# A change to a kernel

A Trainium2 kernel in raw Bass. Each change is traced through the code before it is run; then its result is given, and at the end why.

## The inputs

From the reference program:

~~~python
D_MODEL = 1024
BATCH = 1
SEQ = 256
DEPTH = 1
CHUNK = 64
EPS = 1e-6
D_CONV = D_MODEL
CONV_K = 31
SSM_EXPAND = 2
D_INNER = SSM_EXPAND * D_MODEL
SSM_HEADDIM = 64
SSM_HEADS = D_INNER // SSM_HEADDIM
SSM_GROUPS = 4
SSM_HPG = SSM_HEADS // SSM_GROUPS
SSM_STATE = 128
SSM_CONV_K = 4
N_BRANCHES = 2
IN_GLU = 2 * D_CONV
IN_Z = D_INNER
IN_XBC = D_INNER + 2 * SSM_GROUPS * SSM_STATE
IN_DT = SSM_HEADS
IN_GATE = N_BRANCHES * D_MODEL
D_IN_PROJ = IN_GLU + IN_Z + IN_XBC + IN_DT + IN_GATE
MOE_GROUPS = 8
MOE_EXPERTS_PER_GROUP = 8
N_EXPERTS = MOE_GROUPS * MOE_EXPERTS_PER_GROUP
MOE_TOP_K = 2
D_FF_EXPERT = D_MODEL // 2
MOE_BLOCK = 128
DEPTH_2 = 2
MLA_HEADS = 8
MLA_NOPE = 64
MLA_ROPE = 32
MLA_QK = MLA_NOPE + MLA_ROPE
MLA_V = 64
MLA_Q_RANK = 384
MLA_KV_RANK = 256
ROPE_BASE = 10000.0
Q_BLOCK = 128
GLA_HEADS = 4
GLA_DK = 64
GLA_DV = 128
GLA_GATE_RANK = 16
GLA_TAU = 16.0
GLA_CHUNK = 64
S5_CH = 512
S5_GROUP = 16
S5_GROUPS = S5_CH // S5_GROUP
S5_STATE = 64
def setup_inputs(seed=0):
    out = dict(first_inputs(seed))
    for name, value in second_inputs(seed + 1).items():
        if name != "x":
            out[name + "_2"] = value
    return out
def setup_inputs(seed=0):
    import zlib
    import numpy as np
    out = dict(_drawn_inputs(seed))
    spreads = {}
    factors = {'norm1_g': 7.474,
     'cv_dw_b': 8.0,
     'cv_ln_g': 8.0,
     'cv_ln_b': 8.0,
     'ssm_conv_b': 8.0,
     'd_skip': 99.575,
     'ssm_norm_g': 8.0,
     'b_grp': 8.0,
     'b_er': 7.026,
     'norm1_g_2': 2.864,
     'mla_q_norm_g_2': 8.0,
     'mla_kv_norm_g_2': 8.0,
     'mla_q_head_g_2': 8.0,
     'mla_k_head_g_2': 8.0,
     'gla_b_gate_2': 2.951,
     'gla_out_g_2': 5.898,
     's5_lam_re_2': 64.0,
     's5_lam_im_2': 16.573,
     's5_b_re_2': 31.744,
     's5_b_im_2': 31.768,
     's5_c_re_2': 32.36,
     's5_c_im_2': 32.544,
     's5_log_dt_2': 21.202,
     's5_b_glu_2': 58.622,
     'gate_b_2': 8.0,
     'norm2_g_2': 4.143}
    for name, (base, spread) in spreads.items():
        noise = np.random.default_rng([zlib.crc32(name.encode()), seed]).standard_normal(out[name].shape)
        drawn = base * np.exp(spread * noise) if base else spread * noise
        out[name] = jnp.asarray(drawn.astype(out[name].dtype))
    for name, factor in factors.items():
        out[name] = (out[name] * factor).astype(out[name].dtype)
    return out
~~~

## The kernel

This version passes the check below. Parts that the changes do not touch are left out, as marked.

~~~python
from contextlib import ExitStack
import numpy as np
import concourse.bass as bass
from concourse import mybir
F32 = mybir.dt.float32
I32 = mybir.dt.int32
U32 = mybir.dt.uint32
F32R = mybir.dt.float32r
ALU = mybir.AluOpType
ACT = mybir.ActivationFunctionType
AX = mybir.AxisListType
D = 1024
T = 256
NK = D // 128
NSLOT = 6
NBLK = 80
NEAR = 8
NMORE = NBLK - NEAR
BLKROWS = 32
TAPS = 5
NEXP = 64
EPS = 1e-6
ROUND = 12582912.0
TWO_PI = 6.283185307179586
C1 = 6.28125
C2 = 1.93500518798828125e-3
C3 = 3.0199159819e-7
PAR = [("c", 8), ("bada", 48), ("n1g", 8), ("cw", 248), ("cb", 8), ("lng", 8), ("lnb", 8), ("sw", 96), ("sb", 24),
       ("dtb", 1), ("alog", 1), ("dsk", 16), ("sng", 16), ("n2g", 8), ("fg", 8)]
for _l in range(2):
    PAR += [(f"{_n}{_l}", _w) for _n, _w in (
        ("n1g", 8), ("qng", 3), ("kvg", 2), ("glab", 2), ("gog", 1), ("lre", 16), ("lim", 16), ("ldt", 16),
        ("s5d", 4), ("s5bg", 4), ("gateb", 24), ("n2g", 8))]
CONST = [("ident", 128), ("ones", 128), ("amask", 128), ("lmask", 128), ("before", 128), ("iota", 256), ("upto", 64),
         ("kthr", 8), ("shift", 1), ("m64", 64), ("first", 2), ("id32", 32), ("cos", 32), ("sin", 32)]
ROWS = [("brt", 72), ("qhg0", 96), ("khg0", 96), ("qhg1", 96), ("khg1", 96)]
def offsets(table):
    at, out = 0, {}
    for name, width in table:
        out[name] = (at, width)
        at += width
    return out, at
AFTER = {
    "mm_branch": ("ada_columns", 12), "mm_gate": ("ada_rows", 12), "mm_glu": ("cb", 4), "mm_in": ("cs_row", 16), "mm_inner": ("dt_turned", 1),
    "mm_intra": ("mean_sum", 1), "mm_ket": ("mixed", 32), "mm_kv": ("mm_a", 8), "mm_o": ("mm_b", 8), "mm_out": ("mm_dt", 1), "mm_outer": ("mm_f", 32),
    "mm_pt": ("mm_x", 24), "mm_spread": ("mm_rt", 2), "ginv": ("tail", 24), "mm_q": ("x_turned", 8),
    "mid_mean": ("neg", 2), "mid_inverse": ("dv", 2), "out_half": ("group_sum", 2), "demodulated": ("asg", 2), "expert12": ("par", 16), "expert13": ("x", 16), "expert14": ("const", 16), "ff_high": ("high", 16), "ff_low": ("low", 16), "mm_ff": ("mm_tail", 24),
    "angle": ("ada_row", 12), "eb": ("exp", 32), "exped": ("ln1p", 1), "gate_ln": ("n1", 8), "nh": ("silu_c", 1), "w_high": ("silu_c", 9), "gelu": ("silu_c", 23), "glu": ("sg", 8),
    "groot": ("uc_high", 8), "gsq": ("xa", 24), "head_root": ("xt", 24), "mg_high": ("yc_high", 8), "n_high": ("z_high", 8), "hid_high": ("zg", 32),
    "at": ("centred", 8), "bc": ("col", 1), "branch": ("conv", 24), "fraction": ("dt", 1), "gate_in": ("gt", 4),
    "gqk": ("mod", 12), "h_mid": ("mu", 1), "h_out": ("n1_scaled", 8), "head_sum": ("pads", 2), "hid_low": ("rest", 1), "hid_sq": ("taps", 8), "hid_sum": ("cs_parts", 1),
    "inner": ("ut", 8), "ket": ("uc_low", 8), "latent": ("uc_unit", 8), "mg": ("weighed", 32), "mg_low": ("xdt", 8), "n_low": ("y", 16),
    "n_mid": ("yc", 8), "neg_max": ("yc_low", 8), "oa": ("yz", 16), "ob": ("z_low", 8), "oc": ("zn", 16), "nl": ("eps", 2), "w_low": ("eps", 10), "outer": ("eps", 24),
}
class Line:
    def __init__(self, e, sem):
        self.e, self.sem, self.count, self.last = e, sem, {}, None
    def after(self, *results):
        for r in results:
            self.e.wait_ge(*r)
        if not results and self.last is not None:
            self.e.wait_ge(*self.last)
            self.last = None
        return self.e
    def done(self, ins, sem=None):
        sem = self.sem if sem is None else sem
        n = self.count[sem.name] = self.count.get(sem.name, 0) + 1
        ins.then_inc(sem, 1)
        self.last = (sem, n)
        return self.last
class Ring:
    def __init__(self, e, banks, named, emptied):
        self.e, self.banks, self.open, self.named, self.emptied = e, list(banks), set(), named, emptied
    def take(self, name):
        b = next(b for b in self.banks if b not in self.open)
        self.banks.remove(b)
        self.banks.append(b)
        self.open.add(b)
        self.named[name] = b
        if b in self.emptied:
            self.e.wait_ge(*self.emptied.pop(b))
        return b
    def until(self, b, sem, n):
        self.open.discard(b)
        self.emptied[b] = (sem, n)
class Kernel:
    def __init__(self, nc, ctx, a, out):
        self.nc, self.ctx, self.a, self.out = nc, ctx, a, out
        self.sems = {}
        self.pb = [ctx.enter_context(nc.psum_tensor(f"pb{i}", [128, 512], F32)) for i in range(8)]
        self.h = self.sb("h", [128, NK, T])
        po, pn = offsets(PAR)
        co, cn = offsets(CONST)
        ro, rn = offsets(ROWS)
        self.par_t, self.const_t, self.rows_t = self.sb("par", [128, pn]), self.sb("const", [128, cn]), self.sb("rows", [128, rn])
        self.par = lambda name: self.par_t[:, po[name][0]:po[name][0] + po[name][1]]
        self.con = lambda name: self.const_t[:, co[name][0]:co[name][0] + co[name][1]]
        self.row = lambda name: self.rows_t[:, ro[name][0]:ro[name][0] + ro[name][1]]
        self.mod = self.sb("mod", [128, 48])
        self.gain = self.sb("gain", [128, 16])
        self.misc = self.sb("misc", [128, 256])
        self.tab = self.sb("tab", [128, NMORE + 4], I32)
        with ExitStack() as first:
            self.ring = first.enter_context(nc.sbuf_tensor("ring", [128, NSLOT, 4096], F32))
            self.ar = first.enter_context(nc.sbuf_tensor("ar", [128, 93, 256], F32))
        self.raw = self.sb("raw", [128, 2, 4096], F32R)
        self.parts = self.sb("parts", [128, 4, 4096], F32R)
        self.act = self.sb("act", [128, 80, 256], F32R)
        self.eps = self.misc[:, 0:1]
        self.quarter = self.misc[:, 2:3]
        self.sc = self.misc[:, 8:16]
        self.shift = nc.dram_tensor("shift", (D,), F32, kind="Internal").ap()
        self.held, self.bank = {}, {}
    def sb(self, name, shape, dt=F32):
        return self.ctx.enter_context(self.nc.sbuf_tensor(name, shape, dt))
    def s(self, name):
        name = AFTER[name][0] if name in AFTER else name
        if name not in self.sems:
            self.sems[name] = self.ctx.enter_context(self.nc.semaphore(f"s_{name}"))
        return self.sems[name]
    def at(self, name, n):
        return self.s(name), AFTER[name][1] + n if name in AFTER else n
    def tiles(self, at, n):
        return self.ar[:, at:at + n, :]
    def flat(self, at, n):
        return self.ar[:, :, :].rearrange("p a b -> p (a b)")[:, at * 256:at * 256 + n]
    def scratch(self, at, n):
        return self.ring[:, :, :].rearrange("p s n -> p (s n)")[:, 4 * 4096 + at * 256:4 * 4096 + at * 256 + n]
    def slot(self, i, shape):
        n = 1
        for d in shape[1:]:
            n *= d
        dst = self.ring[0:shape[0], i, 0:n]
        return dst.rearrange("p (k n) -> p k n", k=shape[1]) if len(shape) == 3 else dst
    def turn(self, e, out, x, n=128):
        return e.transpose(out, x, self.con("ident")[0:n, 0:n])
    def group(self, e, out, pairs):
        for i, (l, r) in enumerate(pairs):
            ins = e.matmul(out, l, r, start=(i == 0), stop=(i == len(pairs) - 1))
        return ins
def w_tile(w, k0, k1, c0, c1):
    return w[128 * k0:128 * k1, c0:c1].rearrange("(k p) n -> p k n", p=128)
SQ = {"n1": 0, "y": 8, "ln": 24, "h": 32, "moe": 40, "in0": 48, "cq0": 56, "ckv0": 59, "mid0": 61, "in1": 69, "cq1": 77, "ckv1": 80,
      "mid1": 82}
ROOT = {"n1": 0, "y": 1, "ln": 5, "h": 6, "moe": 7, "in0": 8, "cq0": 9, "ckv0": 10, "in1": 11, "cq1": 12, "ckv1": 13}
SUMS = 7
def square(k, o, x, g):
    if g >= 2:
        o.e.wait_ge(*k.at("squared_sum", g - 1))
    o.done(o.after().activation(k.tiles(85 + g % 2, 1)[:, 0, :], x, ACT.Square), k.s("square"))
def token_sum(k, e, g, r, first, last):
    e.wait_ge(*k.at("square", g + 1))
    if first:
        e.wait_ge(*k.at("root", r))
    for tt in range(2):
        ins = e.matmul(k.pb[SUMS][:, tt:tt + 1], k.tiles(85 + g % 2, 1)[:, 0, 128 * tt:128 * tt + 128], k.con("ones")[:, 0:1],
                       start=(first and tt == 0), stop=(last and tt == 1))
    ins.then_inc(k.s("squared_sum"), 1)
def square_sum(k, e, g, r, first, last):
    e.wait_ge(*k.at("square", g + 1))
    if first and r:
        e.wait_ge(*k.at("root", r))
    e.matmul(k.pb[SUMS][:, 0:T], k.con("ones"), k.tiles(85 + g % 2, 1)[:, 0, :], start=first, stop=last).then_inc(k.s("squared_sum"), 1)
def root(k, o, r, end, width):
    o.e.wait_ge(*k.at("squared_sum", end))
    if r:
        o.e.wait_ge(*k.at("inverse", r))
    o.done(o.after().activation(k.tiles(87, 1)[:, 0, :], k.pb[SUMS][:, 0:T], ACT.Sqrt, scale=1.0 / width, bias=k.eps), k.s("root"))
def inverse_square(k, o, l):
    o.e.wait_ge(*k.at("squared_sum", SQ[f"mid{l}"] + 8))
    inv = k.tiles(88, 1)[:, 0, :]
    o.done(o.after().tensor_scalar(inv, k.pb[SUMS][:, 0:T], 1.0 / D, k.eps, ALU.mult, ALU.add), k.s("mid_mean"))
    o.done(o.after().reciprocal(inv, inv), k.s("mid_inverse"))
# ... lines 174 to 266 left out
        e.matmul(p, wh, both, start=first, stop=False)
        return e.matmul(k.pb[b][:, 0:T], wl, xh, start=False, stop=False)
    e.matmul(k.pb[b][:, 0:T], wl, xh, start=False, stop=False)
    return e.matmul(p, wh, both, start=False, stop=True)
# ... lines 271 to 283 left out
def split_low(k, o, j, half):
# ... lines 285 to 287 left out
    o.done(o.e.tensor_tensor(low[:, s, :], raw[:, s, :], high[:, s, :].bitcast(F32), ALU.subtract), k.s("w_low"))
# ... lines 289 to 304 left out
        ins = e.matmul(k.pb[b][:, i:4:2], k.scratch(17, 256)[:, 128 * i:128 * i + 128], k.con("first"), start=True, stop=True)
# ... lines 306 to 359 left out
    b, ins = product(("dt", 0), mixer_slot(k, e, "dt", 0, [128, 8, 128]), 0)
# ... lines 361 to 372 left out
        b, ins = product(("f", n), w, 128 * (n % 4))
# ... lines 374 to 380 left out
        ins = k.turn(e, k.pb[b][:, 32 * i:32 * i + 32], x, 32)
# ... lines 382 to 548 left out
    o.done(o.after().activation(m_.ex, m_.ex, ACT.Exp, scale=-1.0))
    o.done(o.after().activation(m_.ea, k.par("alog"), ACT.Exp))
    o.done(o.after().activation(m_.ex, m_.ex, ACT.Ln, bias=1.0), k.s("ln1p"))
# ... lines 552 to 653 left out
def tail_low(k, o, j):
# ... lines 655 to 657 left out
    for i in range(2):
        o.e.wait_ge(*k.at("high", 2 * j + i + 1))
        o.done(o.e.tensor_tensor(low[:, s * i:s * i + s, :], raw[:, s * i:s * i + s, :], high[:, s * i:s * i + s, :].bitcast(F32), ALU.subtract), k.s("low"))
def mixer_ve(k, e, o):
# ... lines 662 to 681 left out
    for i in range(8):
        e.wait_ge(*k.at("nh", i + 1))
        o.done(e.tensor_tensor(m_.nl[:, i, :], n1[:, i, :], m_.nh[:, i, :].bitcast(F32), ALU.subtract), k.s("nl"))
# ... lines 685 to 689 left out
    def run_taps(n):
        for _ in range(min(n, ready[0] - taps[0])):
            pair, t = divmod(taps[0], 62)
            j, m = t // 2, 2 * pair + t % 2
# ... lines 694 to 719 left out
        more = 4 + m // 4 < len(SPLIT)
# ... lines 721 to 745 left out
    o.done(o.after(t).tensor_tensor(m_.cs_parts[32:64, :], cs[32:64, :], m_.cs_parts[32:64, :].bitcast(F32), ALU.subtract), k.s("cs_parts"))
# ... lines 747 to 799 left out
    for i in range(8):
        e.wait_ge(*k.at("z_high", i + 1))
        o.done(e.tensor_tensor(m_.zl[:, 2 * i:2 * i + 2, :], z[:, 2 * i:2 * i + 2, :], m_.zh[:, 2 * i:2 * i + 2, :].bitcast(F32), ALU.subtract), k.s("z_low"))
# ... lines 803 to 806 left out
    for m in range(8):
        o.done(e.tensor_tensor(uc[:, m, :], uc[:, m, :], mu, ALU.subtract), k.s("centred"))
# ... lines 809 to 814 left out
    for m in range(8):
        e.wait_ge(*k.at("uc_high", m + 1))
        o.done(e.tensor_tensor(m_.ucl[:, m, :], uc[:, m, :], m_.uch[:, m, :].bitcast(F32), ALU.subtract), k.s("uc_low"))
    def yc_low(m):
        e.wait_ge(*k.at("yc_high", m + 1))
        o.done(e.tensor_tensor(m_.ycl[:, m, :], m_.yc[:, m, :], m_.ych[:, m, :].bitcast(F32), ALU.subtract), k.s("yc_low"))
# ... lines 821 to 857 left out
class Moe:
    def __init__(self, k):
        self.nt = k.flat(8, 2048).rearrange("p (t n) -> p t n", t=2)
        self.wr = k.flat(33, 576).rearrange("p (k n) -> p k n", n=72)
        self.at, self.f = 0, k.flat(38, 1280)
        pair = lambda n: self.new(2 * n).rearrange("p (t n) -> p t n", t=2)
        self.lg = pair(72)
        self.gm, self.em, self.em2, self.gi, self.ei, self.ei2, self.oh8, self.el, self.el2 = (pair(8) for _ in range(9))
        self.pr = pair(64)
        self.neg, self.ssum, self.gif, self.eif, self.eif2, self.dv, self.ex = (self.new(2) for _ in range(7))
        self.junk = pair(8)
        self.ef, self.wt, self.dst = (pair(2) for _ in range(3))
        self.oh, self.ppr = (self.new(256).rearrange("p (t j n) -> p t j n", t=2, j=2) for _ in range(2))
        self.asg = pair(64)
        self.cnt, self.nb, self.bend, self.bs = (self.new(1)[0:64, :] for _ in range(4))
        self.over, self.cmp, self.dg = self.new(8)[0:64, :], self.new(NMORE)[0:64, :], self.new(64)[0:64, :]
        self.pos, self.far, self.base, self.first = (pair(2) for _ in range(4))
# ... lines 875 to 951 left out
        ins = k.turn(e, k.pb[lg][:, 72 * tt:72 * tt + 72], v.rl[0:72, 128 * tt:128 * tt + 128], 72)
# ... lines 953 to 967 left out
    more = ring.take(("count", 0))
# ... lines 969 to 1107 left out
def moe_ve(k, e, o):
# ... lines 1109 to 1117 left out
    both = range(2)
    one = [slice(tt, tt + 1) for tt in both]
# ... lines 1120 to 1126 left out
    t = [o.done(o.after(t[tt]).tensor_tensor(v.pr[:, tt, :].rearrange("p (g n) -> p g n", n=8), lg[:, tt, 8:72].rearrange("p (g n) -> p g n", n=8),
# ... lines 1128 to 1130 left out
    t = [o.done(o.after(t[tt]).tensor_reduce(v.el[:, tt, :], v.pr[:, tt, :].rearrange("p (g n) -> p n g", n=8), AX.X, ALU.add)) for tt in both]
# ... lines 1132 to 1146 left out
    for tt in both:
        o.done(e.tensor_tensor(v.dv[:, one[tt]], v.em2[:, tt, 0:1], v.em[:, tt, 0:1], ALU.subtract), k.s("dv"))
# ... lines 1149 to 1166 left out
    def count_more(step):
# ... lines 1168 to 1173 left out
        elif step == 1:
            o.done(o.after().tensor_copy(v.bend, p[0:64, 2:3]))
            o.done(o.after().tensor_scalar(v.cmp, iota[0:64, 0:NMORE], v.bend, None, ALU.is_ge))
            o.done(o.after().tensor_scalar(v.bs, v.bend, v.nb, float(BLKROWS), ALU.subtract, ALU.mult))
            o.done(o.after().tensor_scalar(v.bs, v.bs, k.con("shift")[0:64, :], None, ALU.add))
            o.done(o.after().tensor_scalar(v.dg, k.con("ident")[0:64, 0:64], v.bs, None, ALU.mult), k.s("blocks"))
        else:
# ... lines 1181 to 1183 left out
            for tt in both:
                o.done(o.after().tensor_tensor(v.ppr[:, tt, :, :], v.oh[:, tt, :, :], b, ALU.mult))
                o.done(o.after().tensor_reduce(v.dst[:, tt, :], v.ppr[:, tt, :, :], AX.X, ALU.add))
                o.done(o.after().tensor_tensor(v.base[:, tt, :], v.base[:, tt, :], v.dst[:, tt, :], ALU.subtract))
# ... lines 1188 to 1267 left out
    on = UNITS[i][4]
# ... lines 1269 to 1299 left out
    for step, tiles in enumerate(TILES):
# ... lines 1301 to 1311 left out
    at = sum(FIRST_BRANCH[:step])
    return range(at, at + FIRST_BRANCH[step]) if step >= 0 else range(0)
class Layer:
    def __init__(self, k, l):
# ... lines 1316 to 1318 left out
        self.cq, self.ckv, self.gq, self.gk, self.gr, self.su = (k.tiles(at, n) for at, n in ((20, 3), (23, 2), (25, 2), (27, 2), (29, 4), (33, 4)))
# ... lines 1320 to 1337 left out
        self.at = k.scratch(17, 512).rearrange("p (b n) -> p b n", b=2)
        self.gsq = k.scratch(20, 1024).rearrange("p (h n) -> p h n", h=4)
        self.groot, self.ginv = k.scratch(24, 256), k.scratch(0, 256)
        self.bt = [k.flat(57 + 2 * i, 512).rearrange("p (t n) -> p t n", t=4) for i in range(2)]
        self.ct = [k.flat(61 + 2 * i, 512).rearrange("p (s n) -> p s n", s=16) for i in range(2)]
        buf = [k.flat(69 + 2 * i, 512).rearrange("p (q n) -> p q n", q=2) for i in range(8)]
        self.sn, self.cs, (self.pr, self.pi, self.sx, self.sy) = buf[0:2], buf[2:4], buf[4:8]
# ... lines 1345 to 1354 left out
        self.both = [both_halves(k, 56 + m if m < 24 else m - 24, 24 + m) for m in range(32)]
        self.relu, self.hsq = k.tiles(80, 2), k.tiles(82, 2)
def unit_place(v, name):
    for x in ("cq", "ckv", "gq", "gk", "gr", "su"):
        if name.startswith(x) and name[len(x):].isdigit():
            to = {"cq": v.cq, "ckv": v.ckv, "gq": v.gq, "gk": v.gk, "gr": v.gr, "su": v.su}[x]
# ... lines 1361 to 1391 left out
        at = AT[name]
# ... lines 1393 to 1425 left out
def layer_pe(k, e, l, emptied_by):
    v = Layer(k, l)
    n = v.n
    ring, s5_ring, mla_ring = (Ring(e, banks, k.bank, emptied_by) for banks in ([0, 1], [2, 3], [5, 6, 7]))
# ... lines 1430 to 1434 left out
        for i, (name, cols, at, wide, on) in enumerate(UNITS):
# ... lines 1436 to 1465 left out
        ts, at = slice(128 * tt, 128 * tt + 128), 4 * l + 2 * tt + hb
# ... lines 1467 to 1540 left out
            b = mla_ring.take(("gate_in", l))
            for n in range(2):
                ins = e.matmul(k.pb[b][:, 256 * n:256 * n + 256], w[:, 128 * n:128 * n + 128], v.lr[0:16, :], start=True, stop=True)
            ins.then_inc(k.s("mm_gate"), 1)
            mla_ring.until(b, *k.at("gate_in", 2 * l + 2))
        elif phase == "turn_p":
            turn_prob(i)
        elif phase == "intra":
            attend(3)
            ab = [mla_ring.take(("ga", 2 * l + n)) for n in range(2)]
            e.wait_ge(*k.at("gqk", 3 * l + 2))
            for h in range(4):
                n, hp = h // 2, 64 * (h % 2)
                for c in range(4):
                    sp, col, s = 64 * (c % 2), 64 * (2 * n + c // 2), slice(64 * c, 64 * c + 64)
                    ins = e.matmul(k.pb[ab[h % 2]][sp:sp + 64, col:col + 64], v.gkt[hp:hp + 64, n, s], v.gqt[hp:hp + 64, n, s], start=True, stop=True)
            ins.then_inc(k.s("mm_intra"), 1)
            for n in range(2):
                mla_ring.until(ab[n], *k.at("at", 2 * l + n + 1))
        elif phase == "inside":
            b = mla_ring.take(("ket", l))
            e.wait_ge(*k.at("gqk", 3 * l + 3))
            for tt in range(2):
                for n in range(2):
                    ins = k.turn(e, k.pb[b][:, 256 * tt + 128 * n:256 * tt + 128 * n + 128], v.ke[:, n, 128 * tt:128 * tt + 128])
            ins.then_inc(k.s("mm_ket"), 1)
            mla_ring.until(b, *k.at("ket", l + 1))
        elif phase == "state":
            db = [mla_ring.take(("d", 2 * l + n)) for n in range(2)]
            e.wait_ge(*k.at("ket", l + 1))
            after_unit(k, e, l, "gv1")
            for h in range(4):
                n, hp = h // 2, 64 * (h % 2)
                for c in range(3):
                    sp, tt = 64 * (c % 2), c // 2
                    col = 128 * (2 * n + tt)
                    ins = e.matmul(k.pb[db[c % 2]][hp:hp + 64, col:col + 128], v.ket[sp:sp + 64, tt, 64 * h:64 * h + 64], v.gv[sp:sp + 64, tt, 128 * h:128 * h + 128],
                                   start=True, stop=True)
            ins.then_inc(k.s("mm_state"), 1)
            for b in db:
                mla_ring.until(b, *k.at("st", l + 1))
        elif phase == "inner":
            ib = [mla_ring.take(("ib", 2 * l + n)) for n in range(2)]
            e.wait_ge(*k.at("at", 2 * l + 2))
            for h in range(4):
                n = h // 2
                for c in range(4):
                    sp, tt = 64 * (c % 2), c // 2
                    ins = e.matmul(k.pb[ib[c % 2]][:, 64 * (2 * h + tt):64 * (2 * h + tt) + 64], v.gv[sp:sp + 64, tt, 128 * h:128 * h + 128],
                                   v.at[sp:sp + 64, h % 2, 64 * (2 * n + tt):64 * (2 * n + tt) + 64], start=True, stop=True)
            ins.then_inc(k.s("mm_inner"), 1)
            for n in range(2):
                mla_ring.until(ib[n], *k.at("inner", 2 * l + n + 1))
        elif phase == "outer":
            eb = [mla_ring.take(("eb", 2 * l + n)) for n in range(2)]
            e.wait_ge(*k.at("st", l + 1))
            for h in range(4):
                n, hp = h // 2, 64 * (h % 2)
                for c in range(1, 4):
                    ins = e.matmul(k.pb[eb[h % 2]][:, 64 * (4 * n + c):64 * (4 * n + c) + 64], v.st[hp:hp + 64, n, c - 1, :],
                                   v.gqt[hp:hp + 64, n, 64 * c:64 * c + 64], start=True, stop=True)
            ins.then_inc(k.s("mm_outer"), 1)
            for n in range(2):
                mla_ring.until(eb[n], *k.at("outer", 2 * l + n + 1))
        elif phase == "gss":
            b = mla_ring.take(("gss", l))
            e.wait_ge(*k.at("gsq", 2 * l + 2))
            for h in range(4):
                ins = e.matmul(k.pb[b][32 * h:32 * h + 32, 0:T], k.con("ones")[:, 0:32], v.gsq[:, h, :], start=True, stop=True)
            ins.then_inc(k.s("gss"), 1)
            mla_ring.until(b, *k.at("groot", l + 1))
        elif phase == "ginv":
            bs = [mla_ring.take(("spread", 2 * l + n)) for n in range(2)]
            e.wait_ge(*k.at("ginv", l + 1))
            for h in range(4):
                ins = e.matmul(k.pb[bs[h // 2]][:, 256 * (h % 2):256 * (h % 2) + 256], k.con("ident")[:, 32 * h:32 * h + 1].to_broadcast([128, 128]), v.ginv, start=True, stop=True)
                if h % 2:
                    ins.then_inc(k.s("mm_spread"), 1)
            for n in range(2):
                mla_ring.until(bs[n], *k.at("ob", 2 * l + n + 1))
# ... lines 1621 to 1633 stand in the diff
            e.wait_ge(*k.at("s5_y", 4 * l + u // 2))
        e.wait_ge(*k.at("scanned", 8 * l + u + 1))
        for j, (z, i) in enumerate(((v.pr, 0), (v.pi, 0), (v.sx, 1), (v.sy, 1))):
            for q in range(2):
                r0 = 32 * (2 * (u % 2) + q)
                ins = e.matmul(k.pb[4][r0:r0 + 32, 0:T], v.ct[i][:, 2 * u + q, :], z[:, q, :], start=(j == 0), stop=(j == 3))
        ins.then_inc(k.s("mm_out"), 1)
    def space(step, u):
        if step == "make" and u == 2:
            e.wait_ge(*k.at("s5_bc", 320 * (l + 1)))
            inputs(0)
        elif step == "scan" and u < 7:
            inputs(u + 1)
        elif step == "out":
            outputs(u)
        elif step == "last" and u == 2:
            w = landed("glu", [128, 4, 512])
            e.wait_ge(*k.at("gelu", 4 * l + 4))
            for m in range(4):
                b = ring.take(("glu", 4 * l + m))
                k.group(e, k.pb[b][:, 0:T], [(w[:, i, 128 * m:128 * m + 128], v.oc[:, i, :]) for i in range(4)]).then_inc(k.s("mm_glu"), 1)
                ring.until(b, *k.at("glu", 4 * l + m + 1))
    def branch(br, m, ring):
        name, x = BRANCHES[br][0], (v.oa, v.ob, v.oc)[br]
        w, at = landed(name, [128, 4, 1024]), 24 * l + 8 * br + m
        e.wait_ge(*k.at(("oa", "ob", "oc")[br], (4 * l + 4, 2 * l + 2, l + 1)[br]))
        b = ring.take(("branch", at))
        k.group(e, k.pb[b][:, 0:T], [(w[:, i, 128 * m:128 * m + 128], x[:, i, :]) for i in range(4)]).then_inc(k.s("mm_branch"), 1)
        ring.until(b, *k.at("branch", at + 1))
    def first_branch(step):
        for m in first_branch_of(step):
            branch(0, m, ring)
    weave(units, main, space, first_branch)
    emptied_by[4] = k.at("s5_y", 4 * l + 4)
    wide = Ring(e, [0, 1, 2, 3, 4, 5, 6], k.bank, emptied_by)
    ring = wide
    for br in (1, 2):
        for m in range(8):
            branch(br, m, wide)
        if br == 1:
            units.upto("gate23")
    def halved_product(b, j, i, x, first, last, late=None, late_from=0):
        wl, wh = halves(k, j, [8, 512])
        c0 = 128 * i
        for kt in range(8):
            xl, xh = x(kt)
            if late:
                e.wait_ge(*k.at(late, late_from + kt + 1))
            e.matmul(k.pb[b][:, 0:T], wh[:, kt, c0:c0 + 128], xh, start=(first and kt == 0), stop=False)
            e.matmul(k.pb[b][:, 0:T], wl[:, kt, c0:c0 + 128], xh, start=False, stop=False)
            ins = e.matmul(k.pb[b][:, 0:T], wh[:, kt, c0:c0 + 128], xl, start=False, stop=(last and kt == 7))
        ins.then_inc(k.s("mm_ff"), 1)
    mid = SQ[f"mid{l}"]
    for j in range(10):
        e.wait_ge(*k.at("ff_low", 2 * (NSPLIT * l + j + 1)))
        for i in range(4):
            m = 4 * j + i
            b = wide.take(("ff", 72 * l + m))
            if j < 2:
                halved_product(b, j, i, lambda kt: (v.mgl[:, kt, :], v.mgh[:, kt, :]), True, True, "mg_low", 8 * l)
                wide.until(b, *k.at("h_mid", 8 * l + m + 1))
                if m >= 2:
                    square_sum(k, e, mid + m - 2, ROOT[f"ckv{l}"] + 1, m == 2, False)
            else:
                wl, wh = halves(k, j, [8, 512])
                for kt in range(8):
                    e.wait_ge(*k.at("n_low", 8 * l + kt + 1))
                    ins = wide_product(k, e, b, wl[:, kt, 128 * i:128 * i + 128], wh[:, kt, 128 * i:128 * i + 128], both_halves(k, 16 + kt, 8 + kt),
                                       v.nh[:, kt, :], kt == 0, kt == 7)
                ins.then_inc(k.s("mm_ff"), 1)
                wide.until(b, *k.at("hid_sum", 32 * l + m - 7))
                if m == 8:
                    square_sum(k, e, mid + 6, 0, False, False)
                    square_sum(k, e, mid + 7, 0, False, True)
    for half in range(2):
        bs = [wide.take(("ff2", 8 * l + 4 * half + i)) for i in range(4)]
        for kb in range(4):
            j = 10 + 4 * half + kb
            e.wait_ge(*k.at("ff_low", 2 * (NSPLIT * l + j + 1)))
            e.wait_ge(*k.at("hid_low", 32 * l + 8 * kb + 8))
# ... lines 1714 to 1754 left out
def ff_low(k, o, l, j):
    raw, (low, high) = ff_raw(k, o.e, l, j), halves(k, j, [8, 512])
    for i in range(2):
        o.e.wait_ge(*k.at("ff_high", 2 * (NSPLIT * l + j) + i + 1))
        o.done(o.e.tensor_tensor(low[:, 4 * i:4 * i + 4, :], raw[:, 4 * i:4 * i + 4, :], high[:, 4 * i:4 * i + 4, :].bitcast(F32), ALU.subtract), k.s("ff_low"))
# ... lines 1760 to 1768 left out
def space_steps_ve(k, e, o, l, part):
# ... lines 1770 to 1776 left out
    if part == 0:
# ... lines 1778 to 1782 left out
        ts_(p["kr"], p["kr"], ROUND, None, ALU.subtract, ALU.bypass)
# ... lines 1784 to 1804 left out
    elif part == 4:
# ... lines 1806 to 1811 left out
        tt_(p["ci"], p["u"], p["w"], ALU.subtract)
# ... lines 1813 to 1819 left out
        for i, (name, cols, at, wide, on) in enumerate(UNITS):
# ... lines 1821 to 1893 left out
        o.done(o.after(t).activation(s, s, ACT.Sin, scale=6.283185))
        o.done(e.activation(c, c, ACT.Sin, scale=-6.283185, bias=k.quarter), k.s("waves"))
# ... lines 1896 to 1968 left out
def layer_ve(k, e, o, l):
# ... lines 1970 to 1978 left out
        for i, (name, cols, at, wide, on) in enumerate(UNITS):
# ... lines 1980 to 1998 left out
    def rope(tt, i, x, g):
# ... lines 2000 to 2010 left out
        t2 = o.done(e.tensor_tensor(r[2], x1, sin, ALU.mult))
        t3 = o.done(e.tensor_tensor(r[3], x2, cos, ALU.mult))
        o.done(o.after(t2).tensor_tensor(x1, r[0], r[1], ALU.subtract))
        o.done(o.after(t3).tensor_tensor(x2, r[2], r[3], ALU.add), k.s("roped"))
# ... lines 2015 to 2020 left out
    def main(phase, i):
# ... lines 2022 to 2079 left out
                e.wait_ge(*k.at("mm_gate", l + 1))
                b = k.pb[k.bank["gate_in", l]]
                for n in range(2):
                    o.done(e.tensor_scalar(v.bc[:, n, :], b[:, 256 * n:256 * n + 256], k.par(f"glab{l}")[:, n:n + 1], None, ALU.add), k.s("gate_in"))
        elif phase == "exp" and i == 3:
            after_unit(k, e, l, "gr2")
            e.wait_ge(*k.at("eb", 10 * l + 1))
            o.done(o.after().scalar_tensor_tensor(v.gqt, v.gq, 0.125, v.eb, ALU.mult, ALU.mult), k.s("gqk"))
            e.wait_ge(*k.at("eb", 10 * l + 2))
            o.done(e.tensor_tensor(v.gkt, v.gk, v.enb, ALU.mult), k.s("gqk"))
            e.wait_ge(*k.at("eb", 10 * l + 10))
            o.done(e.tensor_tensor(v.ke, v.ke, v.gk, ALU.mult), k.s("gqk"))
        elif phase == "keep_p":
            for kt in range(i // 2 + 1):
                n = prob_turned(l, i, kt)
                e.wait_ge(*k.at("mm_pt", n + 1))
                if i:
                    e.wait_ge(*k.at("mm_o", 4 * l + i))
                o.done(e.tensor_copy(v.pt[kt].rearrange("p s n -> p (s n)"), k.pb[k.bank["pt", n]][:, :]), k.s("pt"))
            if i == 0:
                e.wait_ge(*k.at("gate_ln", l + 1))
                o.done(o.after().scalar_tensor_tensor(v.x, v.bc, 0.0, v.x, ALU.min, ALU.subtract))
                o.done(o.after().tensor_scalar(v.x, v.x, 1.0 / 16, None, ALU.mult))
                o.after()
                for n in range(2):
                    for c in range(4):
                        s = slice(64 * c, 64 * c + 64)
                        o.done(e.tensor_tensor_scan(v.bc[:, n, s], k.con("ones")[:, 0:64], v.x[:, n, s], 0.0, ALU.mult, ALU.add),
                               k.s("bc") if (n, c) == (1, 3) else None)
        elif phase == "inside":
            e.wait_ge(*k.at("mm_intra", l + 1))
            e.wait_ge(*k.at("mm_pt", 6 * l + 6))
            for b in range(2):
                o.done(e.tensor_tensor(v.at[:, b, :].rearrange("p (s n) -> p s n", s=4), k.pb[k.bank["ga", 2 * l + b]][:, 0:256].rearrange("p (s n) -> p s n", s=4),
                                       k.con("m64").unsqueeze(1).to_broadcast([128, 4, 64]), ALU.mult), k.s("at"))
        elif phase == "ket":
            e.wait_ge(*k.at("mm_ket", l + 1))
            o.done(e.tensor_copy(v.ket.rearrange("p t n -> p (t n)"), k.pb[k.bank["ket", l]][:, :]), k.s("ket"))
        elif phase == "st":
            e.wait_ge(*k.at("mm_state", l + 1))
            t = [None, None]
            for c in range(3):
                for n in range(2):
                    d = k.pb[k.bank["d", 2 * l + c % 2]][:, 128 * (2 * n + c // 2):128 * (2 * n + c // 2) + 128]
                    if c == 0:
                        t[n] = o.done(e.tensor_copy(v.st[:, n, 0, :], d))
                    else:
                        t[n] = o.done(o.after(t[n]).scalar_tensor_tensor(v.st[:, n, c, :], v.st[:, n, c - 1, :], v.eb[:, n, 64 * c + 63:64 * c + 64], d, ALU.mult, ALU.add),
                                      k.s("st") if (n, c) == (1, 2) else None)
        elif phase == "inner_kept":
            o4 = v.ob.rearrange("p h (t c n) -> p h t c n", t=2, c=2)
            e.wait_ge(*k.at("mm_inner", l + 1))
            for c in range(2):
                o.done(e.tensor_copy(o4[:, :, :, c, :], k.pb[k.bank["ib", 2 * l + c]][:, :].rearrange("p (h t n) -> p h t n", h=4, t=2)), k.s("inner"))
        elif phase == "outer_kept":
            e.wait_ge(*k.at("mm_outer", l + 1))
            o.after()
            for hp in range(2):
                for n in range(2):
                    to = v.ob[:, 2 * n + hp, 64:256]
                    o.done(e.tensor_tensor(to, to, k.pb[k.bank["eb", 2 * l + hp]][:, 256 * n + 64:256 * n + 256], ALU.add), k.s("outer") if n else None)
            o.done(o.after().tensor_tensor(v.gr, v.gr, v.ob, ALU.mult))
        elif phase == "ginv":
            e.wait_ge(*k.at("groot", l + 1))
            o.done(o.after().reciprocal(v.ginv, v.groot), k.s("ginv"))
        elif phase == "ob":
            for n in range(2):
                hs = slice(2 * n, 2 * n + 2)
                e.wait_ge(*k.at("mm_spread", 2 * l + n + 1))
                o.done(e.scalar_tensor_tensor(v.ob[:, hs, :].rearrange("p h n -> p (h n)"), v.gr[:, hs, :].rearrange("p h n -> p (h n)"), k.par(f"gog{l}"),
                                              k.pb[k.bank["spread", 2 * l + n]][:, :], ALU.mult, ALU.mult), k.s("ob"))
    def fraction(u):
        s, c = v.sn[u % 2], v.cs[u % 2]
        e.wait_ge(*k.at("angle", 2 * (8 * l + u + 1)))
        o.done(o.after().tensor_scalar(c, s, ROUND, ROUND, ALU.add, ALU.subtract))
        o.done(o.after().tensor_tensor(s, s, c, ALU.subtract), k.s("fraction"))
    def demodulate(u):
        s, c = v.sn[u % 2], v.cs[u % 2]
        e.wait_ge(*k.at("mm_in", 8 * l + u + 1))
        e.wait_ge(*k.at("waves", 8 * l + u + 1))
# ... lines 2160 to 2174 stand in the diff
        done = []
        for z, w in ((v.sx, v.pr), (v.sy, v.pi)):
            for q in range(2):
                mg = p["mag"][:, 2 * u + q:2 * u + q + 1].to_broadcast([128, 256])
                t = o.done(e.tensor_tensor_scan(z[:, q, :], mg, w[:, q, :], 0.0, ALU.mult, ALU.add))
            done.append(t)
        if u == 6:
            keep_o(3)
        t1 = o.done(o.after(done[0]).tensor_tensor(v.pr, v.sx, c, ALU.mult))
        t2 = o.done(o.after(done[1]).scalar_tensor_tensor(v.pi, v.sy, -1.0, s, ALU.mult, ALU.mult))
        o.done(o.after(t1).tensor_tensor(v.sx, v.sx, s, ALU.mult))
        o.done(o.after(t2).tensor_tensor(v.sy, v.sy, c, ALU.mult), k.s("scanned"))
    def s5_y(g):
        e.wait_ge(*k.at("mm_out", 8 * l + 2 * g + 2))
        o.done(e.scalar_tensor_tensor(v.oc[:, g, :], v.su[:, g, :], k.par(f"s5d{l}")[:, g:g + 1], k.pb[4][:, 0:T], ALU.mult, ALU.add), k.s("s5_y"))
    def space(step, u):
        if step == "make" and u == 0:
            fraction(0)
        elif step == "demod":
            if u in (2, 4, 6):
                s5_y(u // 2 - 1)
            demodulate(u)
        elif step == "scan":
            scan(u)
            if u < 7:
                fraction(u + 1)
        elif step == "last" and u == 0:
            s5_y(3)
        elif step == "last" and u == 2:
            e.wait_ge(*k.at("glu", 4 * l + 4))
            o.done(o.after().tensor_tensor(v.oc, v.oc, v.sg, ALU.mult), k.s("oc"))
    e.wait_ge(*k.at("s5_bc", 320 * (l + 1)))
    crb, cib = (p[n].unsqueeze(2).to_broadcast([128, 16, 32]) for n in ("cr", "ci"))
    wide = [b.rearrange("p q n -> p (q n)").rearrange("p (s n) -> p s n", s=16) for b in (v.pr, v.pi, v.sx)]
    o.done(o.after().tensor_tensor(wide[0], v.ct[1], cib, ALU.mult))
    o.done(e.tensor_tensor(wide[1], v.ct[0], cib, ALU.mult))
    t1 = o.done(e.tensor_tensor(wide[2], v.ct[1], crb, ALU.mult))
    t2 = o.done(e.tensor_tensor(v.ct[0], v.ct[0], crb, ALU.mult))
    o.done(o.after(t1).scalar_tensor_tensor(v.ct[1], wide[1], -1.0, wide[2], ALU.mult, ALU.subtract), k.s("s5_c"))
    o.done(o.after(t2).tensor_tensor(v.ct[0], v.ct[0], wide[0], ALU.subtract), k.s("s5_c"))
    def branch(br, m):
        at = 24 * l + 8 * br + m
        acc, g = k.pb[k.bank["branch", at]][:, 0:T], v.gate[:, (8 * br + m) % 16, :]
        e.wait_ge(*k.at("mm_branch", at + 1))
        after_unit(k, e, l, f"gate{8 * br + m}")
        if br == 0:
            o.done(e.tensor_tensor(v.mg[:, m, :], acc, g, ALU.mult), k.s("branch"))
        else:
            t = o.done(e.tensor_tensor(v.tmp[:, m % 2, :], acc, g, ALU.mult), k.s("branch"))
            o.done(o.after(t).tensor_tensor(v.mg[:, m, :], v.mg[:, m, :], v.tmp[:, m % 2, :], ALU.add), k.s("mg"))
    def first_branch(step):
        for m in first_branch_of(step - 1):
            branch(0, m)
    weave(units, main, space, first_branch)
    first_branch(len(TILES))
    def mg_low(m):
        e.wait_ge(*k.at("mg_high", 8 * l + m + 1))
        o.done(e.tensor_tensor(v.mgl[:, m, :], v.mg[:, m, :], v.mgh[:, m, :].bitcast(F32), ALU.subtract), k.s("mg_low"))
    ff_low(k, o, l, 0)
    for br in (1, 2):
        for m in range(8):
            branch(br, m)
            if br == 2 and m:
                mg_low(m - 1)
        if br == 1:
            units.upto("gate23")
    mg_low(7)
    def hid_low(m):
        e.wait_ge(*k.at("hid_high", 32 * l + m + 1))
        return o.done(e.tensor_tensor(v.low[m], v.hsq[:, m % 2, :], v.high[m].bitcast(F32), ALU.subtract), k.s("hid_low"))
    def n_low(m):
        e.wait_ge(*k.at("n_high", 8 * l + m + 1))
        o.done(e.tensor_tensor(v.nl[:, m, :], v.n[:, m, :], v.nh[:, m, :].bitcast(F32), ALU.subtract), k.s("n_low"))
    low_done = [None, None]
    for j in range(NSPLIT):
        if j == 0:
            ff_low(k, o, l, 1)
        elif j == 2:
            n_low(7)
            ff_low(k, o, l, 3)
# ... lines 2255 to 2293 left out
def layer_po(k, e, l):
# ... lines 2295 to 2298 left out
    for i, part in enumerate(("re", "im")):
        sb, sc = k.a[f"s5b_{part}{l}"], k.a[f"s5c_{part}{l}"]
        for par in range(2):
            for q in range(4):
                p0 = 32 * q + 16 * par
                e.dma_start(v.bt[i][p0:p0 + 16, :, 64 * par:64 * par + 64], sb.rearrange("(t q) i p -> q i t p", q=8)[2 * q + par]).then_inc(k.s("s5_bc"), 16)
# ... lines 2305 to 2310 left out
def build(nc, a, out):
    with ExitStack() as ctx:
        k = Kernel(nc, ctx, a, out)
# ... lines 2314 to 2372 left out
    for name, (at, width) in offsets(PAR)[0].items():
        table[:cols[name].shape[0], at:at + width] = cols[name]
    line = np.zeros((1, sum(w for _, w in ROWS)), np.float32)
    for name, (at, width) in offsets(ROWS)[0].items():
# ... lines 2377 to 2413 left out
~~~

## The check

Each version is built for the chip and then run in the instruction-level simulator with its race detector on. The run must end, and the outputs must be finite and agree with the reference within bounds. A version can fail by a data race, a semaphore race, a deadlock, NaN or inf, wrong values, a read of memory that it has not written, or a refusal by the build. The simulator fills memory that was never written with NaN and refuses most reads of bytes that still belong to an earlier tile.

## Change 1, to the kernel above

~~~diff
--- before.py
+++ after.py
@@ -1621,13 +1621,13 @@
     def inputs(u):
         c = u // 2
         after_unit(k, e, l, f"su{c}")
-        both = [s5_ring.take(("s5_in", 16 * l + 2 * u + q)) for q in range(2)]
+        both = [s5_ring.take(("s5_in", 16 * l + 2 * u + i)) for i in range(2)]
         for i in range(2):
             for q in range(2):
                 r0 = 32 * (2 * (u % 2) + q)
-                ins = e.matmul(k.pb[both[q]][:, 256 * i:256 * i + 256], v.bt[i][r0:r0 + 32, c, :], v.su[r0:r0 + 32, c, :], start=True, stop=True)
-        for q in range(2):
-            s5_ring.until(both[q], *k.at("demodulated", 16 * l + 2 * u + q + 1))
+                ins = e.matmul(k.pb[both[i]][:, 256 * q:256 * q + 256], v.bt[i][r0:r0 + 32, c, :], v.su[r0:r0 + 32, c, :], start=True, stop=True)
+        for i in range(2):
+            s5_ring.until(both[i], *k.at("demodulated", 16 * l + 2 * u + i + 1))
         ins.then_inc(k.s("mm_in"), 1)
     def outputs(u):
         if u % 2 == 0 and (u or l):
@@ -2160,15 +2160,13 @@
         if u or l:
             e.wait_ge(*k.at("mm_out", 8 * l + u))
         o.after()
-        for q in range(2):
-            b = k.pb[k.bank["s5_in", 16 * l + 2 * u + q]]
-            vr, vi = b[:, 0:256], b[:, 256:512]
-            o.done(e.tensor_tensor(v.pr[:, q, :], vr, c[:, q, :], ALU.mult))
-            o.done(e.tensor_tensor(v.sx[:, q, :], vi, s[:, q, :], ALU.mult))
-            o.done(e.tensor_tensor(v.pi[:, q, :], vi, c[:, q, :], ALU.mult))
-            t = o.done(e.tensor_tensor(v.sy[:, q, :], vr, s[:, q, :], ALU.mult), k.s("demodulated"))
-        o.done(o.after(t).tensor_tensor(v.pr, v.pr, v.sx, ALU.add))
-        o.done(e.tensor_tensor(v.pi, v.pi, v.sy, ALU.subtract))
+        vr, vi = (k.pb[k.bank["s5_in", 16 * l + 2 * u + i]][:, :].rearrange("p (q n) -> p q n", q=2) for i in range(2))
+        o.done(e.tensor_tensor(v.pr, vr, c, ALU.mult))
+        t1 = o.done(e.tensor_tensor(v.sy, vr, s, ALU.mult), k.s("demodulated"))
+        t2 = o.done(e.tensor_tensor(v.sx, vi, s, ALU.mult))
+        t3 = o.done(e.tensor_tensor(v.pi, vi, c, ALU.mult), k.s("demodulated"))
+        o.done(o.after(t2).tensor_tensor(v.pr, v.pr, v.sx, ALU.add))
+        o.done(o.after(t3).tensor_tensor(v.pi, v.pi, v.sy, ALU.subtract))
     def scan(u):
         s, c = v.sn[u % 2], v.cs[u % 2]
         o.after()
~~~

### Trace

1. The diff, hunk by hunk.
- `inputs(u)`: the two banks taken from `s5_ring` (banks 2 and 3) are now indexed by `i` (re, im) rather than `q`. The matmul destination becomes `k.pb[both[i]][:, 256*q:256*q+256]`. The `until` counts run over `i`. `mm_in` is unchanged.
- `demodulate(u)`: eight half-width multiplies become four `[128, 2, 256]` multiplies. `vr` and `vi` are whole banks viewed as `p q n`. `demodulated` is incremented after the last read of `vr` and after the last read of `vi`. The tokens `t1`, `t2`, `t3` replace `t`.

2. Names and bank keys. `take(("s5_in", 16*l + 2*u + i))` with i in 0..1 gives keys 0 and 1 for l=0, u=0, keys 6 and 7 for u=3, keys 14 and 15 for u=7, and 30 and 31 for l=1, u=7. The vector side looks up `k.bank["s5_in", 16 * l + 2 * u + i]` over the same range. Key i holds re for i=0 and im for i=1 on both sides, since `v.bt[0]` is loaded from `s5b_re` and `v.bt[1]` from `s5b_im` in `for i, part in enumerate(("re", "im"))`. No stale name remains.

3. Values per column. Bank `both[0]` gets columns 0..255 for q=0 and 256..511 for q=1, both with `v.bt[0]`. `rearrange("p (q n) -> p q n", q=2)` makes [128, 2, 256], with q=0 in the first half. Formerly `pr[q] = vr_q*c_q`, `sx = vi*s`, `pi = vi*c`, `sy = vr*s`; the new lines compute the same products over both q. `c` and `s` are `buf` views of [128, 2, 256], so the shapes agree. Arithmetic is unchanged.

4. Operand legality. Each multiply has one PSUM input (`vr` or `vi`) and one SBUF input (`c` or `s`), with an SBUF output. The PSUM page of the Trainium skill allows one PSUM tensor input per VectorE instruction. A read of 512 fp32 columns is one 2 KiB bank, so nothing crosses a bank. Each matmul still writes 256 columns inside one bank.

5. Counting `demodulated`. It shares the semaphore of `asg`, offset 2. Two increments per u remain. For u=0, l=0 the first follows `sy`, the second read of `vr`, and carries count 1; `until(both[0], ..., 1)` wants that. The second follows `pi`, the last read of `vi`, count 2, matching i=1. For u=7 they are 15 and 16. When u+1 takes the banks again, bank 2 waits on the re count and bank 3 on the im count, and by then `vr` or `vi` respectively has been read twice. The earlier read of the same bank (`pr` before `sy`, `sx` before `pi`) is before it on VectorE's FIFO queue. Reuse across u is ordered.

6. VectorE read-after-write. `o.after(t2)` waits on the line semaphore at the count of `sx`; `pr` incremented that same semaphore one earlier, so reaching `sx`'s count means both increments occurred. `o.after(t3)` waits on `demodulated` at `pi`'s count; `sy` incremented that semaphore one earlier, so the count includes both. The add into `pr` and the subtract into `pi` are therefore covered. `t1` is never used, which loses nothing because `sy` is contained in `t3`'s count. After the subtract, `scan` opens with `o.after()`, a wait on `o.last`, which is the subtract or a later VectorE instruction. No hazard is left here.

7. The reads against the writes. `demodulate` still waits `mm_in >= 8*l + u + 1`, raised by the final matmul (i=1, q=1). The TensorE page states that matmuls complete in program order, so all four have landed. VectorE does not meet TensorE on these banks at that time. The WAR of `v.pr` against the out matmuls is still held by the unchanged wait on `mm_out`.

8. The four matmuls against each other. For u=0: `r0 = 32*(2*(u%2) + q)` is 0 for q=0 and 32 for q=1. The operands are `v.bt[i][r0:r0+32, c, :]` and `v.su[r0:r0+32, c, :]`, so K=32 and the row tile follows the start partition: row tile 0 for q=0, row tile 32 for q=1. The output has 128 partitions, all four quadrants. Is there any point where two different row tiles target one bank with nothing between them?

Old issue order, with banks 2 and 3: (i0,q0) tile 0 to bank 2; (i0,q1) tile 32 to bank 3; (i1,q0) tile 0 to bank 2; (i1,q1) tile 32 to bank 3. Every bank only ever sees one row tile within a u.

New order: (i0,q0) tile 0 to bank 2, columns 0..255; (i0,q1) tile 32 to bank 2, columns 256..511; (i1,q0) tile 0 to bank 3; (i1,q1) tile 32 to bank 3. The first two are back to back, in different row tiles, into one bank and the same four quadrants. For u=3, `r0` is 64 and 96, with the same shape; u=7 likewise.

9. What orders that pair? No wait stands between the two `e.matmul` calls; the only increment is `ins.then_inc(k.s("mm_in"), 1)` after all four. TensorE's program order is not enough here: the TensorE page describes matmuls in distinct row groups as running concurrently, starting about 4 ns apart. The PSUM page says different row tiles may not access one bank at the same time and that software must synchronise them; two such writes into one bank × quadrant raise `PSUM_COLLISION`, and disjoint columns are no defence. The suspicion stands: an unordered PSUM bank conflict, on every u of both layers.

10. Do the other printed tiled matmuls show this shape? `ab[h % 2]` goes with `hp = 64*(h % 2)`; `db[c % 2]` with `sp = 64*(c % 2)`; `ib[c % 2]` likewise; `eb[h % 2]` with `hp`. Each gives one bank to one row tile. In `outputs`, the row span is all 128 partitions and q picks an output quadrant, so those are column tiles, which may share bank 4. The new `inputs` is the one printed place that mixes row tiles in a bank.

11. Secondary effects. `start=True` on the second matmul clears the bank's written bits, not its data, and nothing accumulates afterwards, so that alone harms no value. The ring takes two banks and releases two, so no deadlock arises.

12. Weighing. Values, counts, bank recycling and VectorE ordering all hold. The fault met first is in `inputs(0)` of layer 0: row tiles 0 and 32 both write bank 2 with nothing ordering them. It is in the code on every schedule. The remaining uncertainty is whether the simulator's race detector models row-tile concurrency. The forecast is a data race by PSUM bank conflict.

Verdict before the run: it fails with a data race (chance of passing: 14 in 100).

### Result

The version failed with a data race.

~~~text
PsumBankConflict: PSUM bank conflict (core 0): PE WRITE(pb2) and the earlier PE WRITE(pb2) both use PSUM bank 2, partitions 0-31, and nothing orders them: the earlier instruction is PE instruction #4383 and engine PE is only synchronized with PE instructions through #4366. PSUM collision: two Tensor Engine matmuls from different row tiles (stationary operands at SBUF partitions 0 and 32, tiling mode 32x128) write the same PSUM bank quadrant (partitions 0-127 and 0-127) without ordering. The PE array runs different row tiles of one tiling mode concurrently; on trn2 this is NRT error 1004 (PSUM_COLLISION) at 4 or more fp32 columns per matmul and silently wrong sums at 1-2 columns.
Prior Instruction I-8919 :  PE Matmult wait:S[s_h_moe]>=2 out=[dt.float32@pb2_set:[[512, 128], [1, 256]]] in=[dt.float32@ar_set+8448:[[23808, 32], [1, 256]], dt.float32@ar_set+14592:[[23808, 32], [1, 128]]] start_tensor_calc=True stop_tensor_calc=True tile_size=(32, 128) tile_position=(0, 0) 
Current Instruction I-8920 :  PE Matmult out=[dt.float32@pb2_set+256:[[512, 128], [1, 256]]] in=[dt.float32@ar_set+770304:[[23808, 32], [1, 256]], dt.float32@ar_set+776448:[[23808, 32], [1, 128]]] start_tensor_calc=True stop_tensor_calc=True tile_size=(32, 128) tile_position=(32, 0) 
~~~

## Trying a fix

Steps 8 and 9 found this: I-8919 and I-8920 are the i=0 matmuls of q=0 and q=1, row tiles 0 and 32, both into pb2. The repair must make TensorE wait for the q=0 pair before the q=1 pair, keeping the re and im banks.

~~~diff
--- before.py
+++ after.py
@@ -1623,11 +1623,13 @@
         after_unit(k, e, l, f"su{c}")
         both = [s5_ring.take(("s5_in", 16 * l + 2 * u + i)) for i in range(2)]
-        for i in range(2):
-            for q in range(2):
-                r0 = 32 * (2 * (u % 2) + q)
+        for q in range(2):
+            r0 = 32 * (2 * (u % 2) + q)
+            if q:
+                e.wait_ge(*k.at("mm_in", 16 * l + 2 * u + 1))
+            for i in range(2):
                 ins = e.matmul(k.pb[both[i]][:, 256 * q:256 * q + 256], v.bt[i][r0:r0 + 32, c, :], v.su[r0:r0 + 32, c, :], start=True, stop=True)
+            ins.then_inc(k.s("mm_in"), 1)
         for i in range(2):
             s5_ring.until(both[i], *k.at("demodulated", 16 * l + 2 * u + i + 1))
-        ins.then_inc(k.s("mm_in"), 1)
     def outputs(u):
         if u % 2 == 0 and (u or l):
@@ -2156,5 +2158,5 @@
     def demodulate(u):
         s, c = v.sn[u % 2], v.cs[u % 2]
-        e.wait_ge(*k.at("mm_in", 8 * l + u + 1))
+        e.wait_ge(*k.at("mm_in", 16 * l + 2 * u + 2))
         e.wait_ge(*k.at("waves", 8 * l + u + 1))
         if u or l:
~~~

The wait stands between the row tiles, and its count is raised by the last q=0 matmul, so both earlier writes have finished. `mm_in` now rises twice per u; `demodulate` waits for the second rise, and bank reuse still follows `demodulated`. No new semaphore is needed, and `AFTER` shows no later user of `cs_row` beyond `mm_in`. The risk is a left-out wait on `mm_in` with the old count, which is unlikely. Chance of passing: 87 in 100.

The patched version passed the check.

The run confirms that one wait on `mm_in` between the q=0 and q=1 pairs orders the row tiles, and that the doubled count in `demodulate` fits; the patched version was not run on a chip. The patch cures the fault and keeps the re and im banks and the four wide multiplies. It gives up the overlap of the two row tiles. The split by q is not the only repair: (i=0, q=0) and (i=1, q=1) first, then one wait, then the other two, would also keep the row tiles of each bank apart; that order was not run. Whether a left-out line waits on `mm_in` cannot be read in the print; the passing run met no failure from one.

## Why change 1 failed

The rule is the one in the Trainium skill's PSUM page: TensorE writes from different row tiles may not share a bank × quadrant at the same time, and software must order them. Before the change `both[q]` gave each bank one row tile within a u, and the wait on `demodulated` separated the tiles of successive u's. A chip is harmed too: the page measured error 1004 at 4 or more columns, and here there are 256.

The trace in hindsight. Steps 8 and 9 decided it, and they hold: step 8 wrote out the issue order with row tile and bank for each matmul, and step 9 looked for a wait between the first pair. The first result settles the doubt left in step 12, whether the checker models row-tile concurrency: it does. The failing run stopped before the reading side of steps 3 to 7. The patched version ran through it and passed, with the four wide multiplies and the `demodulated` counts unchanged. What `o.last` is when `scan` opens still rests on `weave`, whose lines are left out. Step 10 speaks of printed places; transposes whose operand is in left-out lines were not examined.

To carry over. When a change re-indexes which PSUM bank a row-tiled matmul writes, list bank and operand start partition for each matmul in issue order. Writes from two different row tiles of one tiling mode into one bank × quadrant need a wait or an explicit drain between them, even at disjoint columns.
